# A change to a kernel

A Trainium2 kernel in raw Bass. Each change is traced through the code before it is run; then its result is given, and at the end why.

## The inputs

From the reference program:

~~~python
D_MODEL = 1024
BATCH = 1
SEQ = 1024
DEPTH = 1
GRID_W = 64
CTX_LEN = 256
D_MIX = 1024
D_FOURIER = 256
N_FOURIER_GROUPS = 4
FOURIER_GROUP = D_FOURIER // N_FOURIER_GROUPS
HEAD_DIM = 64
N_NA_HEADS = 12
D_NA = N_NA_HEADS * HEAD_DIM
NA_ROWS_MAX = 8
NA_COLS = 16
ROPE_THETA = 10000.0
N_GROUPS = 4
EXPERTS_PER_GROUP = 8
N_EXPERTS = N_GROUPS * EXPERTS_PER_GROUP
TOP_K = 2
D_EXPERT = 512
MOE_BLOCK = 128
N_MOD = 6
D_IN_PROJ = D_FOURIER + 3 * D_NA
EPS = 1e-6
kernel_name = "hymba_fnet_natten_hmoe_dit"
_drawn_inputs = setup_inputs
def setup_inputs(seed: int = 0) -> dict:
    key = jax.random.key(seed)
    ks = jax.random.split(key, 20)
    f32 = jnp.float32
    nrm = lambda k, shape, s: jax.random.normal(k, shape, f32) * s
    return {
        "x": nrm(ks[0], (BATCH, SEQ, D_MODEL), 1.0),
        "c": nrm(ks[1], (BATCH, D_MODEL), 1.0),
        "ctx": nrm(ks[2], (BATCH, CTX_LEN, D_MODEL), 1.0),
        "c_ctx": nrm(ks[3], (D_MODEL,), 1.0),
        "w_ada": nrm(ks[4], (DEPTH, D_MODEL, N_MOD * D_MODEL), 0.5 * D_MODEL ** -0.5),
        "b_ada": nrm(ks[5], (DEPTH, N_MOD * D_MODEL), 0.02),
        "g_norm1": 1.0 + nrm(ks[6], (DEPTH, D_MODEL), 0.05),
        "w_in": nrm(ks[7], (DEPTH, D_MODEL, D_IN_PROJ), D_MODEL ** -0.5),
        "w_fmix": nrm(ks[8], (DEPTH, D_FOURIER, D_FOURIER), D_FOURIER ** -0.5),
        "rpb": nrm(ks[9], (DEPTH, N_NA_HEADS, 2 * NA_ROWS_MAX - 1, 2 * NA_COLS - 1), 0.2),
        "g_out": 1.0 + nrm(ks[10], (DEPTH, D_MIX), 0.05),
        "w_out": nrm(ks[11], (DEPTH, D_MIX, D_MODEL), D_MIX ** -0.5),
        "g_norm2": 1.0 + nrm(ks[12], (DEPTH, D_MODEL), 0.05),
        "w_router_group": nrm(ks[13], (DEPTH, D_MODEL, N_GROUPS), D_MODEL ** -0.5),
        "w_router_expert": nrm(ks[14], (DEPTH, D_MODEL, N_EXPERTS), D_MODEL ** -0.5),
        "w_gate": nrm(ks[15], (DEPTH, N_EXPERTS, D_MODEL, D_EXPERT), D_MODEL ** -0.5),
        "w_up": nrm(ks[16], (DEPTH, N_EXPERTS, D_MODEL, D_EXPERT), D_MODEL ** -0.5),
        "w_down": nrm(ks[17], (DEPTH, N_EXPERTS, D_EXPERT, D_MODEL), D_EXPERT ** -0.5),
        "g_final": 1.0 + nrm(ks[18], (D_MODEL,), 0.05),
    }
def setup_inputs(seed=0):
    import zlib
    import numpy as np
    out = dict(_drawn_inputs(seed))
    spreads = {}
    factors = {'g_norm1': 3.441, 'rpb': 3.594, 'g_out': 3.268, 'g_norm2': 2.883}
    for name, (base, spread) in spreads.items():
        noise = np.random.default_rng([zlib.crc32(name.encode()), seed]).standard_normal(out[name].shape)
        drawn = base * np.exp(spread * noise) if base else spread * noise
        out[name] = __import__('jax').numpy.asarray(drawn.astype(out[name].dtype))
    for name, factor in factors.items():
        out[name] = (out[name] * factor).astype(out[name].dtype)
    return out
~~~

## The kernel

This version passes the check below. Parts that the changes do not touch are left out, as marked.

~~~python
from contextlib import ExitStack
import numpy as np
import concourse.bass as bass
from concourse import mybir
F32 = mybir.dt.float32
F32R = mybir.dt.float32r
BF16 = mybir.dt.bfloat16
I32 = mybir.dt.int32
ALU = mybir.AluOpType
ACT = mybir.ActivationFunctionType
AX = mybir.AxisListType
P = 128
D = 1024
KD = D // P
N = 1024
NT = N // P
L = 256
GW = 64
HD = 64
NH = 12
HP = NH // 2
DF = 256
DN = NH * HD
# ... lines 24 to 34 left out
LOC = max(max(n) for n in NEAR)
KEYS = LOC + L
# ... lines 37 to 39 left out
QUAD = 32
GROUPS = P // QUAD
BLOCKS = 3
CAP = BLOCKS * QUAD
SLICE = D // GROUPS
ES = DE // GROUPS
OVB = (2 * N) // (CAP + 1)
RC = 241
# ... lines 48 to 53 stand in the diff
WO_FIRST = 20
LISTED = 27
AWAKE_HEADS, AWAKE_SCORES = 16, 12
AWAKE_COLUMNS, AWAKE_TOKENS = 5, 20
AWAKE_SUMS, AWAKE_MIX, AWAKE_CHOICE, AWAKE_RANK, AWAKE_LIST, AWAKE_ROWS = 4, 3, 14, 12, 24, 30
DIRECT, SUMMED = (0, 2, 4, 7), (1, 3, 5, 6)
EARLY_CHOICE = 5
# ... lines 61 to 63 left out
    def __init__(self, engine, sem, base=0):
        self.engine, self.sem, self.base, self.n = engine, sem, base, 0
# ... lines 66 to 80 left out
        self.before, self.route_c = d["before"], d["route_c"]
class Mem:
    def __init__(self, nc, stack):
        self.nc, self.stack = nc, stack
    def sb(self, name, shape, dt=F32):
        return self.stack.enter_context(self.nc.sbuf_tensor(name, shape, dt))
    def ps(self, name, shape, dt=F32):
        return self.stack.enter_context(self.nc.psum_tensor(name, shape, dt))
    def sem(self, name):
        return self.stack.enter_context(self.nc.semaphore(name))
def halves_of(x):
    return x.rearrange("p (c n) -> p c n", c=2)
def first_tiles(nc, m, a, s):
    with ExitStack() as stack:
        t = Mem(nc, stack)
# ... lines 96 to 99 left out
        part = t.sb("part", [P, 2, KD])
# ... lines 101 to 243 left out
def load_pair(sp, a, s, hp):
    sp.dma_start(s.heads[hp % 2], a.qk_rows[hp]).then_inc(s.qk_in[hp % 2], 16)
def near_keys(i):
    half, j = tile_order()[i]
# ... lines 248 to 257 left out
def project(nc, m, a, s):
# ... lines 259 to 261 left out
    with ExitStack() as stack:
# ... lines 263 to 274 left out
        acc = [s.home[:, b * D:(b + 1) * D] for b in range(2)]
# ... lines 276 to 280 left out
        half, quarter = N // 2, N // 4
# ... lines 282 to 325 left out
        with nc.Block(no_gpsimd_drain=True) as block:
            @block.sync
            def _(sp):
# ... lines 329 to 337 left out
                def store_keys(p):
                    sp.wait_ge(moved, FIRST[QC0 + p + 1] - FIRST[1])
                    sp.dma_start(a.qk_rows[p][:, 3 * N:3 * N + L], kcon[p % 2]).then_inc(context_out[p % 2], 16)
# ... lines 341 to 378 left out
                sp.wait_ge(plain_out, 16 * HP)
                for w in range(2):
                    sp.wait_ge(turned_out[w], 16 * HP)
                    sp.wait_ge(context_out[w], 16 * (HP // 2))
# ... lines 383 to 388 left out
            def _(pool):
# ... lines 390 to 400 left out
                for i in range(2):
                    pool.memset(s.first_bias[i][:, LOC:LOC + L], 0.0).then_inc(folded[0], 1)
                pool.wait_ge(folded[0], FOLDS + 2)
            @block.scalar
            def _(act):
# ... lines 406 to 450 left out
                def key(p, g):
                    m = FIRST[QC0 + p] + 2 + g
                    act.wait_ge(done, m + 1)
                    if g == 2:
# ... lines 455 to 458 left out
                        act.activation(kcon[p % 2], p_a[m % 3][:, 0:L], ACT.Copy).then_inc(moved, 1)
# ... lines 460 to 538 left out
                act.wait_ge(roped[1], HP)
# ... lines 540 to 545 left out
            def _(dve):
# ... lines 547 to 559 left out
                def lows(g, halves=(0, 1)):
                    for r in halves:
                        part = (slice(None), slice(4 * r, 4 * r + 4), slice(g * 256, (g + 1) * 256))
                        dve.wait_ge(x_high, 2 * g + r + 1)
                        dve.tensor_tensor(s.x_low[part], s.mod[:, 4 * r:4 * r + 4, :], s.x_high[part], ALU.subtract).then_inc(x_low, 1)
# ... lines 565 to 672 left out
            def _(pe):
# ... lines 674 to 700 left out
                def part(c, k, x, n0, n1):
                    first = (k % 4) * 256
                    return half_chunk(s, x, 2 * c + k // 4)[:, first + n0:first + n1]
# ... lines 704 to 783 left out
                for p in range(HP):
# ... lines 785 to 791 left out
                    channels(c, 4, 1, slice(N, N + L))
# ... lines 793 to 804 left out
def attention(nc, m, a, s):
    TILES = tile_order()
    STEPS = HP * NT
    with ExitStack() as stack:
        t = Mem(nc, stack)
        head = lambda b, first, n: s.heads[b][:, first:first + n]
        qp, qr, kr = ([head(b, w * N, N) for b in range(2)] for w in range(3))
        kc = [head(b, 3 * N, L) for b in range(2)]
        square, last_square, scrap = s.raw[1][:, 0:512], s.raw[1][:, 512:512 + P], s.raw[1][:, 1023:1024]
        vh, table = s.vh, s.low_home[:, 0:NT * N].rearrange("p (i n) -> p i n", i=NT)
        SPLIT_AT = {2 * NT + 6 * i: i for i in range(EARLY)}
        STORE_AT = {2 * NT + 2: 0, 3 * NT + 2: 1, 4 * NT + 2: 2, 4 * NT + 6: 3}
        prob = [t.sb(f"prob{b}", [P, 2, KEYS]) for b in range(2)]
        TURNS = 10 * P
        probt = [t.sb(f"probt{b}", [P, TURNS + P]) for b in range(2)]
        top, rsum, rinv = ([s.raw[1][:, first + 16 * b:first + 16 * b + 2] for b in range(2)] for first in (768, 800, 832))
        spread = [s.spread[:, b * P:(b + 1) * P] for b in range(2)]
        p_s = t.ps("p_s", [P, 4 * 512])
        p_t = s.p_turn
        p_o = t.ps("p_o", [P, 512])
        v_in, tab_in, zeroed, c_in = s.v_in, [t.sem(f"tab_in{g}") for g in range(2)], t.sem("zeroed"), t.sem("c_in3")
# ... lines 826 to 828 left out
        def turned_keys(h, k, half, j):
# ... lines 830 to 832 left out
            return (k * P, P) if k < 2 else (L + sum(group[:k - 2]), group[k - 2])
# ... lines 834 to 840 left out
        with nc.Block(no_gpsimd_drain=True) as block:
            @block.sync
            def _(sp):
                def tables(hp, i):
                    load_bias(sp, a, table[:, i, :], hp, i, tab_in[i // 4])
                sp.dma_start(s.vctx[:], a.v_rows[N:N + L, :].rearrange("(c p) n -> p c n", p=P)).then_inc(c_in, 16)
# ... lines 847 to 849 left out
                for n in range(STEPS):
                    hp, i = divmod(n, NT)
                    if hp + 1 < HP:
                        sp.wait_ge(biased, 2 * max(n + 1, 3))
                        tables(hp + 1, i)
                    if i == 0 and 0 < hp and hp + 1 < HP:
                        load_pair(sp, a, s, hp + 1)
                    if i in (3, 5, 7) and hp + 1 < HP:
# ... lines 858 to 862 left out
                    if NT <= n < NT + EARLY:
                        k = MIX_ORDER[n - NT]
                        sp.dma_start(s.wo_raw[n - NT], a.w_out[k * P:(k + 1) * P, :]).then_inc(s.wo_in, 16)
                    if n == STEPS - NT + 2:
                        for k in range(EARLY, KD):
                            sp.dma_start(s.wo_raw[k], a.w_out[MIX_ORDER[k] * P:(MIX_ORDER[k] + 1) * P, :]).then_inc(s.wo_in, 16)
            @block.gpsimd
            def _(pool):
                pool.memset(table[:, :, LOC:LOC + L], 0.0).then_inc(zeroed, 1)
                pool.memset(s.acc, 0.0).then_inc(zeroed, 1)
                pool.wait_ge(zeroed, 2)
                def add_squares(hp, g):
# ... lines 875 to 878 left out
                    part = s.acc.rearrange("p (h n) -> p h n", h=2)[:, :, 2 * g * P:2 * (g + 1) * P]
                    pool.tensor_tensor(part, part, square.rearrange("p (h n) -> p h n", h=2), ALU.add).then_inc(summed, 1)
# ... lines 881 to 886 left out
                pool.wait_ge(squared, 2 * HP + 2)
                pool.wait_ge(summed, 2 * HP)
                part = late_tiles(s.acc)
                pool.tensor_tensor(part, part, square[:, 0:2 * P].rearrange("p (h n) -> p h n", h=2), ALU.add).then_inc(summed, 1)
                pool.wait_ge(summed, 2 * HP + 1)
            @block.scalar
            def _(act):
# ... lines 894 to 898 left out
                def square_pair(hp, g):
                    u = 2 * hp + g
                    part = nat_part(hp, g)
# ... lines 902 to 904 left out
                    act.activation(square.rearrange("p (h n) -> p h n", h=2), part, ACT.Square).then_inc(squared, 1)
                def split(i):
                    act.wait_ge(s.wo_in, 16 * EARLY)
                    k = MIX_ORDER[i]
                    act.activation(s.wo_high[i][:], s.wo_raw[i], ACT.Copy, scale=s.vcol[:, 80 + k:81 + k]).then_inc(s.half_high, 1)
                for n in range(STEPS + 2):
# ... lines 911 to 924 left out
                    if n == STEPS - NT + 3:
                        act.wait_ge(normed, STEPS - NT + 1)
                        for b in range(2):
                            act.activation(s.first_high[:, 3 * b:3 * b + 3, :], s.nat[:, 3 * b:3 * b + 3, 0:P], ACT.Copy).then_inc(first_split, 1)
                    if n == STEPS:
                        act.activation(scrap, s.ones[:, 0:1], ACT.Sqrt)
                        act.wait_ge(normed, STEPS - 2)
                        act.wait_ge(summed, 2 * HP)
                        act.activation(square[:, 0:2 * P].rearrange("p (h n) -> p h n", h=2), late_tiles(s.nat[:, HP - 1, :]), ACT.Square).then_inc(squared, 1)
# ... lines 934 to 940 left out
            def _(dve):
# ... lines 942 to 967 left out
                def invert(n):
                    dve.wait_ge(exped, 2 * n + 2)
                    c.step(dve.reciprocal(rinv[n % 2][:], rsum[n % 2][:]))
                    dve.tensor_copy(spread[n % 2].rearrange("p (h d) -> p h d", h=2),
                                    rinv[n % 2][:].unsqueeze(2).to_broadcast([P, 2, HD])).then_inc(inverted, 1)
# ... lines 973 to 983 left out
                def add_last(n):
                    hp, i, half, j = spots(n)
                    nat, acc = s.nat[:, hp, i * P:(i + 1) * P], s.acc[:, i * P:(i + 1) * P]
                    dve.wait_ge(normed, n + 1)
                    dve.wait_ge(summed, 2 * HP - 1)
                    c.step(dve.tensor_tensor(last_square, nat, nat, ALU.mult))
                    dve.tensor_tensor(acc, acc, last_square, ALU.add).then_inc(last_squares, 1)
                def first_low():
                    for b in range(2):
                        part = slice(3 * b, 3 * b + 3)
# ... lines 994 to 1014 left out
            def _(pe):
# ... lines 1016 to 1060 left out
                def weigh(n):
# ... lines 1062 to 1069 left out
                    if n == 0:
                        pe.wait_ge(c_in, 16)
                    for k in range(5):
                        for h in range(2):
# ... lines 1074 to 1078 left out
                            else:
                                far = k - 3 if h == 0 else k
                                v = s.vctx[:, far, hp * P + h * HD:hp * P + (h + 1) * HD]
# ... lines 1082 to 1084 left out
                def sums(*tiles):
                    for i in tiles:
                        pe.matmul(s.group_sums[:, i:i + 1], s.acc[:, i * P:(i + 1) * P], s.ones[:, 0:1], start=True, stop=True)
                for n in range(STEPS + 2):
# ... lines 1089 to 1096 left out
                    if n == STEPS:
                        pe.wait_ge(pt_dve, STEPS)
                        pe.wait_ge(summed, 2 * HP)
                        sums(0, 4, 1)
                sums(5)
                pe.wait_ge(summed, 2 * HP + 1)
# ... lines 1103 to 1110 left out
def mix_and_route(nc, m, a, s):
    with ExitStack() as stack:
        t = Mem(nc, stack)
        home = lambda first, n: s.arena[:, first * 512:(first + n) * 512]
        gate1, scale2, shift2 = s.raw[1][:, 0:D], s.raw[1][:, D:2 * D], home(18, 2)
        xt = [s.raw[2][:, b * D:(b + 1) * D].rearrange("p (k n) -> p k n", k=KD) for b in range(2)]
        xrow, gated = [home(12 + 2 * b, 2) for b in range(2)], home(16, 2)
        one_e, rk, total = (keep_part(s, n) for n in ("one_e", "rk", "total"))
        f_first = [t.sb(n, [P, KD - HP, P], F32R) for n in ("f_high", "f_low")]
        nt_odd = [t.sb(n, [P, KD, P], F32R) for n in ("nt_high", "nt_low")]
        wr = t.sb("wr", [P, KD, NG + NE])
        wrs, pair = t.sb("wrs", [P, KD, P // 2]), t.sb("pair", [P, NG + NE])
        before, ones_b = t.sb("before", [P, P], BF16), t.sb("ones_b", [P, P], BF16)
        consts = t.sb("route_c", [P, RC])
        desc, iota, digits = consts[:, 0:NT * EPG].rearrange("p (i e) -> p i e", i=NT), consts[:, 64:64 + P], consts[:, 192:224]
        junk = t.sb("junk4", [P, D], BF16)
# ... lines 1127 to 1134 left out
        p_r = t.ps("p_r", [P, 512])
        c_in, x_in = s.const_in, s.x_in
        split_high, split_low = t.sem("split_high"), t.sem("split_low")
# ... lines 1138 to 1143 stand in the diff
        chosen, placed, exps_in, exps = t.sem("chosen"), t.sem("placed"), t.sem("exps_in"), t.sem("exps")
        coded, matched, listed_ok = t.sem("coded"), t.sem("matched"), t.sem("listed_ok")
        small = lambda name, *shape: t.sb(name, [P, *shape])
# ... lines 1147 to 1159 left out
        def rows(w, n, i0, i1):
            if n % 2 == 1:
                return nt_odd[w][:, i0:i1, :]
            if i0 >= HP:
                return f_first[w][:, i0 - HP:i1 - HP, :]
            return (s.first_high, s.first_low)[w][:, i0:i1, :]
# ... lines 1166 to 1169 left out
        with nc.Block(no_gpsimd_drain=True) as block:
            @block.sync
            def _(sp):
                def latents(i):
                    if i >= EARLY:
                        sp.wait_ge(s.half_low, WO_FIRST + i + 1)
                    sp.dma_start(s.x1[:, i, :], a.x_perm[i * P:(i + 1) * P, :]).then_inc(x_in[i % 2], 16)
                def row(j, dst):
                    sp.dma_start(dst, a.vec_rows[j:j + 1, :].to_broadcast([P, D])).then_inc(s.first_in, 16)
# ... lines 1179 to 1183 left out
                sp.dma_start(consts[:], a.route_c).then_inc(c_in, 16)
                sp.dma_start(before[:], a.before.bitcast(BF16)).then_inc(c_in, 16)
                sp.dma_start(wr[:], a.w_router.rearrange("(k p) n -> p k n", p=P)).then_inc(c_in, 16)
                for i in range(1, NT):
                    if i >= 2:
                        sp.wait_ge(x_in[i % 2], 16 * (i // 2 + 1))
                    latents(i)
# ... lines 1191 to 1202 stand in the diff
                load_chunk(sp, a, s.raw[2], s.loaded[1], 0, 1)
            @block.gpsimd
            def _(pool):
# ... lines 1206 to 1212 left out
                pool.wait_ge(c_in, 48)
                c.step(pool.tensor_tensor(wrs[:, :, 0:NG + NE], wr[:], s.scale2[:].unsqueeze(2).to_broadcast([P, KD, NG + NE]), ALU.mult))
                pool.wait_ge(chosen, 4)
                for d in range(2):
                    pool.tensor_tensor(code[:, :, d, :], one_e.rearrange("p (k e) -> p k e", e=NE),
                                       digits[:, 2 * NT * d:2 * NT * (d + 1)].unsqueeze(2).to_broadcast([P, 2 * NT, NE]), ALU.mult).then_inc(coded, 1)
# ... lines 1219 to 1225 left out
            def _(act):
                def nat_part(n, b):
                    return s.nat[:, 3 * b:3 * b + 3, n * P:(n + 1) * P]
                def high(n):
                    if n >= 2:
                        act.wait_ge(mixed, n - 1)
                    for b in range(2):
                        act.activation(rows(0, n, 3 * b, 3 * b + 3), nat_part(n, b), ACT.Copy).then_inc(split_high, 1)
                def high_f(n):
                    act.wait_ge(scaled, n + 2)
                    if n >= 2:
                        act.wait_ge(mixed, n - 1)
                    act.activation(rows(0, n, HP, KD), s.fout[:, :, n * P:(n + 1) * P], ACT.Copy).then_inc(split_high, 1)
                def split(i):
                    k = MIX_ORDER[i]
                    act.wait_ge(s.wo_in, 16 * KD)
                    act.activation(s.wo_high[i][:], s.wo_raw[i], ACT.Copy, scale=s.vcol[:, 80 + k:81 + k]).then_inc(s.half_high, 1)
# ... lines 1243 to 1292 left out
            def _(dve):
# ... lines 1294 to 1296 left out
                def group_sums():
                    ts(ss[:, 1, :], s.group_sums[:, 0:NT], 1.0 / DN, None, ALU.mult).then_inc(sums_ok, 1)
# ... lines 1299 to 1305 left out
                def scale_f(n):
                    dve.wait_ge(turned, run_f(n))
                    f = s.fout[:, :, n * P:(n + 1) * P]
                    tt(f, f, p_r[:, 0:P].unsqueeze(1).to_broadcast([P, 2, P]), ALU.mult).then_inc(scaled, 1)
                def low(n):
                    for b in range(2):
                        dve.wait_ge(split_high, 3 * n + b - 1)
                        tt(rows(1, n, 3 * b, 3 * b + 3), s.nat[:, 3 * b:3 * b + 3, n * P:(n + 1) * P],
                           rows(0, n, 3 * b, 3 * b + 3), ALU.subtract).then_inc(split_low, 1)
                def low_f(n):
                    dve.wait_ge(split_high, 3 * n + 1)
                    tt(rows(1, n, HP, KD), s.fout[:, :, n * P:(n + 1) * P], rows(0, n, HP, KD), ALU.subtract).then_inc(split_low, 1)
                def split(i):
                    k = MIX_ORDER[i]
                    dve.wait_ge(s.half_high, WO_FIRST + i + 1)
                    stt(s.wo_low[i][:], s.wo_raw[i], s.vcol[:, 80 + k:81 + k], s.wo_high[i][:], ALU.mult, ALU.subtract).then_inc(s.half_low, 1)
                def residual(n):
                    dve.wait_ge(mixed, n + 1)
# ... lines 1324 to 1333 left out
                def residual_last():
                    n = NT - 1
                    dve.wait_ge(x_in[n % 2], 16 * (n // 2 + 2))
                    for h in range(2):
                        w = slice(h * 512, (h + 1) * 512)
                        x1 = s.x1[:, n, w]
                        dve.wait_ge(mixed, NT + h)
# ... lines 1341 to 1397 left out
                def choose_experts(t):
# ... lines 1399 to 1404 left out
                    tt(both[:, t, :].rearrange("p i (g e) -> p i g e", g=NG), goh[:, t].unsqueeze(3).to_broadcast([P, n, NG, EPG]),
                       esum[:, t].unsqueeze(2).to_broadcast([P, n, NG, EPG]), ALU.mult).then_inc(chosen, 1)
# ... lines 1407 to 1420 left out
                early, late = slice(0, EARLY_CHOICE), slice(EARLY_CHOICE, NT)
                for n in range(NT):
# ... lines 1423 to 1446 left out
                    if n == EARLY_CHOICE:
                        dve.wait_ge(c_in, 48)
                        choose_group(early)
                dve.wait_ge(logits, NT + 1)
                take_logits(late)
                choose_group(late)
                in_group(late)
                choose_experts(late)
                halves = one_e.rearrange("p (k n) -> p k n", k=2)
                dve.wait_ge(scaled_last, 2)
                for k in range(2):
                    step(tt(halves[:, k].rearrange("p (i g e) -> p i g e", i=NT, g=NG), goh[:].unsqueeze(3).to_broadcast([P, NT, NG, EPG]),
                            eoh[:, k].unsqueeze(2).to_broadcast([P, NT, NG, EPG]), ALU.mult))
                dve.sem_inc(chosen, 1)
                dve.wait_ge(placed, 1)
                step(tt(pick.rearrange("p (k i) e -> p k (i e)", k=2), halves, p_r[:, 0:NT * NE].unsqueeze(1).to_broadcast([P, 2, NT * NE]), ALU.mult))
                step(dve.tensor_reduce(rk, pick, AX.X, ALU.add))
                dve.wait_ge(h_out[0], 16 * NT // 2)
                for u in range(0, 2 * NT, 4):
                    tt(match[:, u:u + 4, :], iota.unsqueeze(1).to_broadcast([P, 4, P]), rk[:, u:u + 4].unsqueeze(2).to_broadcast([P, 4, P]),
# ... lines 1467 to 1473 left out
                step(ts(wrap[:], digits1, float(GROUPS), float(GROUPS * N), ALU.mult, ALU.add))
                stt(listed[:, 0, :], digits0, -float(GROUPS * P), wrap[:], ALU.mult, ALU.add).then_inc(listed_ok, 1)
                step(stt(rowf[:], digits0, -float(GROUPS * P), wrap[:], ALU.mult, ALU.add))
                step(stt(wrap[:], digits2, float(GROUPS * N), rowf[:], ALU.mult, ALU.add))
                ts(listed[:, 1, :], wrap[:], float(GROUPS * N), None, ALU.add).then_inc(listed_ok, 1)
# ... lines 1479 to 1494 left out
            def _(pe):
                def turn_f(n):
                    pe.wait_ge(scaled, n + 1)
                    pe.transpose(p_r[:, 0:P], ratio[:, n:n + 1].to_broadcast([P, P]), s.ident[:]).then_inc(turned, 1)
                def part(n, h, i):
                    w = slice(h * 512, (h + 1) * 512)
                    return products(pe, p_y[n % 2][:, h, :], rows(0, n, i, i + 1)[:, 0, :], rows(1, n, i, i + 1)[:, 0, :],
                                    s.wo_high[i][:, w], s.wo_low[i][:, w], start=(i == 0), stop=(i == KD - 1))
# ... lines 1503 to 1518 stand in the diff
                        for i in range(HP, KD):
                            if n == 0 and h == 0:
                                pe.wait_ge(s.half_low, WO_FIRST + i + 1)
                            last = part(n, h, i)
                        if n == NT - 1 and h == 0:
                            last.then_inc(mixed, 1)
                    last.then_inc(mixed, 1)
# ... lines 1526 to 1546 left out
                def route_shift():
                    pe.wait_ge(pool_ok, 6)
                    for k in range(KD):
                        last = pe.matmul(p_l[:, NT * 36:(NT + 1) * 36], s.shift2[:, k:k + 1].to_broadcast([P, P]), wr[:, k, :],
# ... lines 1551 to 1595 left out
                for w in range(2):
                    pe.wait_ge(listed_ok, w + 1)
                    for b in range(BLOCKS):
                        for g in range(GROUPS):
                            last = pe.matmul(p_spread[w][g * QUAD:(g + 1) * QUAD, b * NE:(b + 1) * NE], s.ident[:, b * QUAD:(b + 1) * QUAD], listed[:, w, :],
# ... lines 1601 to 1606 left out
def gather(pool, a, s, n, b):
    slices = a.h_rows.rearrange("n (g d) -> (n g) d", g=GROUPS)
    pool.indirect_dma_start(s.xg[n % 2][:, b * SLICE:(b + 1) * SLICE], None, slices, bass.IndirectOffsetOnAxis(ap=s.token[:, b, n:n + 1], axis=0),
                            bounds_check=GROUPS * N - 1, oob_is_err=False).then_inc(s.gathered[n % 2], 16)
# ... lines 1611 to 1615 left out
    c.step(dve.scalar_tensor_tensor(token, rowf, 2.0 * N, wrap, ALU.add, ALU.add))
    c.step(dve.tensor_scalar(row, rowf, 2.0 * N, None, ALU.add))
class ExpertTiles:
    def __init__(self, t, s):
# ... lines 1620 to 1626 stand in the diff
        self.x_whole = s.keep.rearrange("p (k q) -> p k q", k=KD)
        self.h_whole = s.silu5.rearrange("p (k q) -> p k q", k=KE)
        self.consts = t.sb("route_c5", [P, RC])
# ... lines 1630 to 1638 left out
        self.gate2, self.gate2_slices = t.sb("gate2_rows", [P, D]), t.sb("gate2_slices", [P, SLICE])
class OverTables:
# ... lines 1641 to 1675 left out
    def owners(self, pool, c, s):
        tt, ts, now, other = pool.tensor_tensor, pool.tensor_scalar, self.upto, self.spent
        ends = self.wide[0:1, 0:OVB * NE].rearrange("p (b e) -> p b e", b=OVB)
        c.step(tt(ends, now[0:1, :].unsqueeze(1).to_broadcast([1, OVB, NE]), self.iota[0:1, 0:OVB].unsqueeze(2).to_broadcast([1, OVB, NE]), ALU.subtract))
# ... lines 1680 to 1684 left out
    def starts(self, pool, c):
        U, tt = 2 * NT, pool.tensor_tensor
        pick = self.wide[:, 0:U * NE].rearrange("p (u e) -> p u e", u=U)
        c.step(tt(pick, self.one_e.rearrange("p (u e) -> p u e", u=U), self.first.unsqueeze(1).to_broadcast([P, U, NE]), ALU.mult))
# ... lines 1689 to 1694 left out
    def blocks(self, pool, c):
# ... lines 1696 to 1701 left out
        c.step(tt(hit, self.start.unsqueeze(2).to_broadcast([P, U, OVB]), self.iota[:, 0:OVB].unsqueeze(1).to_broadcast([P, U, OVB]), ALU.subtract))
        c.step(ts(hit, hit, 0.0, None, ALU.is_equal))
        for d in range(2):
            c.step(tt(self.code[:, :, d, :], hit, self.digits[d].unsqueeze(2).to_broadcast([P, U, OVB]), ALU.mult))
# ... lines 1706 to 1710 left out
class ExpertSems:
    def __init__(self, t, s):
        self.loaded, self.gathered, self.used = s.loaded, s.gathered, t.sem("used")
# ... lines 1714 to 1718 left out
def load_chunk(sp, a, raw, loaded, e, j):
    if j < 4:
        src = (a.w_gate, a.w_up)[j // 2][e].rearrange("(p k) n -> p k n", p=P)[:, 4 * (j % 2):4 * (j % 2) + 4, :]
    else:
        src = a.w_down[e].rearrange("(p k) n -> p k n", p=P)[:, 2 * (j - 4):2 * (j - 4) + 2, :]
    sp.dma_start(raw[:, :].rearrange("p (k n) -> p k n", k=src.shape[1]), src).then_inc(loaded, 16)
def every(x, k, count):
    return x.rearrange("p (q k) -> p k q", k=count)[:, k, :]
def part_order():
    order = []
    for n in range(NE + 1):
        order += [(n, c) for c in range(2) if n < NE] + [(n - 1, 2)] * (n >= 1)
    return order, {part: i for i, part in enumerate(order)}
def part_chunks(c):
    return (4, 5) if c == 2 else (c, c + 2)
# ... lines 1734 to 1737 left out
def experts(nc, a, s):
    with ExitStack() as stack:
        t = Mem(nc, stack)
# ... lines 1741 to 1743 left out
def main_experts(nc, a, s, x, q, spare, last):
    loaded, used, gathered, scattered = q.loaded, q.used, q.gathered, q.scattered
    x_turned, silu_ok, h_ok, h_turned, y_made, y_ok = q.x_turned, q.silu_ok, q.h_ok, q.h_turned, q.y_made, q.y_ok
# ... lines 1747 to 1753 stand in the diff
    silu, h = (v[:, 0:BLOCKS * ES].rearrange("p (b e) -> p b e", b=BLOCKS) for v in (x.silu, x.h))
    quad = lambda g: slice(g * QUAD, (g + 1) * QUAD)
    def used_by(n, c):
        return place[n, c] + 1
    with nc.Block() as block:
# ... lines 1759 to 1774 stand in the diff
            sp.wait_ge(used, used_by(NE - 2, 2))
            for b in range(2):
                sp.wait_ge(scattered[b], 16 * BLOCKS * ((NE - 1 - b) // 2 + (NE - 1 - b) % 2))
            last.first_rows(sp, last.a_in)
            sp.wait_ge(used, len(order))
# ... lines 1780 to 1782 left out
        def _(pool):
            y_slices = a.y_rows.rearrange("n (g d) -> (n g) d", g=GROUPS)
            def scatter(n):
                for b in range(BLOCKS):
                    pool.wait_ge(y_ok, BLOCKS * n + b + 1)
                    pool.indirect_dma_start(y_slices, bass.IndirectOffsetOnAxis(ap=s.row[:, b, n:n + 1], axis=0),
                                            x.y[n % 2][:, b * SLICE:(b + 1) * SLICE], None,
                                            bounds_check=2 * GROUPS * N - 1, oob_is_err=False).then_inc(scattered[n % 2], 16)
# ... lines 1791 to 1793 left out
            for n in range(NE):
# ... lines 1795 to 1797 left out
                if n == 1:
                    pool.wait_ge(c_in, SLICES_IN)
# ... lines 1800 to 1816 left out
                if n + 2 < NE:
                    for b in range(1, BLOCKS):
                        pool.wait_ge(used, used_by(n, b - 1))
# ... lines 1820 to 1830 left out
        def _(act):
            for n in range(NE):
                act.wait_ge(used, used_by(n, 1))
# ... lines 1834 to 1840 left out
        def _(dve):
            c = s.chain.on(dve)
            def turn_x(n):
                dve.wait_ge(gathered[n % 2], 16 * BLOCKS * (n // 2 + 1))
                if n >= 2:
                    dve.wait_ge(used, used_by(n - 2, 1))
                dve.transpose(x.xt[n % 2][:].rearrange("p k b q -> p k (b q)").rearrange("p k (b q) -> p k b q", b=BLOCKS),
                              x.xg[n % 2][:, 0:BLOCKS * SLICE].rearrange("p (b q k) -> p k b q", b=BLOCKS, k=KD)).then_inc(x_turned, 1)
            def hidden(n):
# ... lines 1850 to 1854 left out
                if n >= 2:
                    dve.wait_ge(used, used_by(n - 2, 2))
                dve.transpose(x.ht[n % 2][:], h.rearrange("p b (q k) -> p k b q", k=KE)).then_inc(h_turned, 1)
            def move_y(n):
                if n == 0:
                    dve.wait_ge(c_in, SLICES_IN)
                for b in range(BLOCKS):
                    if b == BLOCKS - 1:
                        dve.wait_ge(used, used_by(n, 2))
# ... lines 1864 to 1867 left out
                    dve.tensor_tensor(x.y[n % 2][:, b * SLICE:(b + 1) * SLICE], sums[:, b, :], x.gate2_slices[:], ALU.mult).then_inc(y_ok, 1)
# ... lines 1869 to 1880 left out
            dve.wait_ge(c_in, ROWS_IN)
# ... lines 1882 to 1884 left out
        def _(pe):
            stay_awake(pe, x.p_hl[:, 0, :], s.ident[:], AWAKE_ROWS)
            def first_layer(n):
# ... lines 1888 to 1890 left out
                for c in range(2):
                    i = place[n, c]
                    pe.wait_ge(loaded[i % SLOTS], 32 * (i // SLOTS + 1))
# ... lines 1894 to 1900 left out
                    last.then_inc(used, 1)
            def second_layer(n):
# ... lines 1903 to 1906 left out
                pe.wait_ge(loaded[i % SLOTS], 32 * (i // SLOTS + 1))
                weights = x.slots[i % SLOTS].rearrange("p (k n) -> p k n", k=KE)
                for b in range(BLOCKS):
# ... lines 1910 to 1913 left out
                    last.then_inc(used if b == BLOCKS - 1 else y_made, 1)
# ... lines 1915 to 1928 left out
def spare_blocks(t, a, s, x, q):
# ... lines 1930 to 1972 left out
    def scalar(act, count):
        def body(n):
            act.wait_ge(q.x_turned, n + NE + 1)
            act.activation(x.x_whole, x.p_x[:], ACT.Copy).then_inc(q.x_copied, 1)
            act.wait_ge(q.used, n * 3 + PARTS + 1)
# ... lines 1978 to 1981 left out
    def vector(dve, count):
        def body(n):
            dve.wait_ge(q.silu_ok, n + NE + 1)
            dve.wait_ge(q.used, n * 3 + PARTS + 2)
            dve.tensor_tensor(x.h, x.silu, x.p_u[:], ALU.mult).then_inc(q.h_ok, 1)
            dve.wait_ge(q.used, n * 3 + PARTS + 3)
# ... lines 1988 to 1990 left out
    def tensor(pe, count):
        def body(n):
# ... lines 1993 to 1997 left out
            for j in range(4):
                pe.wait_ge(q.loaded[j // 2], (n + USES + 1) * 32)
# ... lines 2000 to 2003 left out
                if j % 2 == 1:
                    last.then_inc(q.used, 1)
# ... lines 2006 to 2010 left out
            for j in (4, 5):
                pe.wait_ge(q.loaded[j // 2], (n + USES + 1) * 32)
# ... lines 2013 to 2017 left out
            last.then_inc(q.used, 1)
# ... lines 2019 to 2021 left out
def finish(t, a, s, x, q):
    last = Buffers()
# ... lines 2024 to 2027 left out
    eps, half = t.sb("eps6", [P, 2]), t.sb("half6", [P, NT])
# ... lines 2029 to 2038 left out
        last = SUM_ORDER[NT - 1]
# ... lines 2040 to 2101 left out
    def vector(dve):
# ... lines 2103 to 2111 left out
        def norm(i):
            part = slice(i, i + 1)
# ... lines 2114 to 2148 left out
        for h, w in enumerate((left, right)):
            stt(s.x1[:, 6, w], banks[6][:, h, :], rstd[:, 6:7], gains[:, w], ALU.mult, ALU.mult).then_inc(scaled, 1)
    last.a_in, last.first_rows, last.diagonals = a_in, first_rows, diagonals
    last.sync, last.gpsimd, last.tensor, last.scalar, last.vector = sync, gpsimd, tensor, scalar, vector
    return last
def build(nc, arrays, out):
# ... lines 2155 to 2159 left out
    a.v_rows = nc.dram_tensor("v_rows", (N + L, DN), F32).ap()
    a.vec_rows = nc.dram_tensor("vec_rows", (4, D), F32).ap()
    a.qk_rows = nc.dram_tensor("qk_rows", (HP, P, 3 * N + L), F32).ap()
    with ExitStack() as stack:
        m = Mem(nc, stack)
# ... lines 2165 to 2177 left out
        s.loaded, s.gathered = [m.sem(f"loaded{j}") for j in range(SLOTS)], [m.sem(f"gathered{b}") for b in range(2)]
        s.raw_all = m.sb("raw", [P, RING * CHUNK])[:]
        s.raw = [s.raw_all[:, r * CHUNK:(r + 1) * CHUNK] for r in range(RING)]
        flat = s.x1[:].rearrange("p a b -> p (a b)")
        s.heads = [flat[:, (1 - b) * 4 * D:(1 - b) * 4 * D + 3 * N + L] for b in range(2)]
# ... lines 2183 to 2189 left out
        with ExitStack() as begin:
            b = Mem(nc, begin)
            s.cond = b.sb("cond", [P, 2 * KD])
            s.mod, s.home = b.sb("mod", [P, KD, 2 * P]), b.sb("home", [P, CHUNK])
            s.x_high, s.x_low = (b.sb(n, [P, KD, N + L], F32R) for n in ("tokens_high", "tokens_low"))
            s.w_high2, s.w_low2 = (b.sb(n, [P, WHALVES, CHUNK // 2], F32R) for n in ("half_high", "half_low"))
# ... lines 2196 to 2200 left out
            project(nc, b, a, s)
        s.arena = m.sb("arena", [P, KD * (N + L)])
        with ExitStack() as shared:
            early = Mem(nc, shared)
# ... lines 2205 to 2210 stand in the diff
        s.token, s.row = (keep_part(s, n).bitcast(I32).rearrange("p (b e) -> p b e", b=BLOCKS) for n in ("token", "row"))
        with ExitStack() as mixer:
            mm = Mem(nc, mixer)
            s.nat = s.arena[:, 0:HP * N].rearrange("p (k n) -> p k n", k=HP)
            s.wo_raw = [s.arena[:, (HP + i) * D:(HP + i + 1) * D] for i in range(EARLY)] + [s.x1[:, i, :] for i in range(EARLY, KD)]
            s.acc = mm.sb("acc", [P, N])[:]
            s.first_high, s.first_low = (mm.sb(n, [P, HP, P], F32R) for n in ("first_high", "first_low"))
            s.p_turn = mm.ps("p_turn", [P, 3 * 512])
            s.group_sums = s.p_turn[:, 3 * 512 - 2 * NT:3 * 512]
            with ExitStack() as heads:
                hh = Mem(nc, heads)
                s.vctx, s.low_home = hh.sb("vctx", [P, 2, DN]), hh.sb("low_home", [P, NT * N + L])
                s.spread = s.low_home[:, NT * N:NT * N + L]
                attention(nc, hh, a, s)
            for half, n in ((s.wo_high, "wo_high"), (s.wo_low, "wo_low")):
                half += [mm.sb(f"{n}{i}", [P, D], F32R) for i in range(EARLY, KD)]
            mix_and_route(nc, mm, a, s)
        experts(nc, a, s)
def query_order(x):
    g = x.reshape(2, QR, 4, QC, *x.shape[1:]).swapaxes(1, 2)
    return np.ascontiguousarray(g[:, :, ::-1, ::-1].reshape(x.shape))
def grid_order(x):
# ... lines 2233 to 2235 left out
def weight_chunks(w_in):
    qk = w_in[:, DF:DF + 2 * DN].reshape(-1, 2 * NH, HD)[:, :, HEAD_ORDER].reshape(-1, 2, HP, P)
    values = [w_in[:, DF + 2 * DN + 256 * t:DF + 2 * DN + 256 * (t + 1)] for t in range(DN // 256)]
    pairs = [qk[:, :, p].reshape(-1, 2 * P) for p in range(HP)]
    chunks = np.stack(values + pairs + [w_in[:, 0:DF]])
    return np.ascontiguousarray(chunks.reshape(-1, KD, P, 256).transpose(0, 2, 1, 3))
def tile_order():
    return [(half, j) for j in range(4) for half in range(2)]
def bias_tiles(rpb):
    out = np.zeros((NH, NT, P, LOC), np.float32)
    for i, (h, j) in enumerate(tile_order()):
# ... lines 2247 to 2256 left out
def shape_constants():
# ... lines 2258 to 2268 left out
    half = HD // 4
# ... lines 2270 to 2284 left out
    r[:, 240] = np.arange(P) // QUAD
# ... lines 2286 to 2315 left out
~~~

## The check

Each version is built for the chip and then run in the instruction-level simulator with its race detector on. The run must end, and the outputs must be finite and agree with the reference within bounds. A version can fail by a data race, a semaphore race, a deadlock, NaN or inf, wrong values, a read of memory that it has not written, or a refusal by the build. The simulator fills memory that was never written with NaN and refuses most reads of bytes that still belong to an earlier tile.

## Change 1, to the kernel above

~~~diff
--- before.py
+++ after.py
@@ -48,6 +48,7 @@
 CHUNKS, CHUNK = 6, 2048
 RING = 4
 SLOTS = 8
+FIRST_SLOT = 5
 WHALVES = 3
 MIX_ORDER = [2, 3, 4, 5, 6, 7, 0, 1]
 EARLY = 4
@@ -1138,6 +1139,7 @@
         pool_ok, sums_ok, rooted, scaled = t.sem("pool_ok4"), t.sem("sums_ok4"), t.sem("rooted4"), t.sem("scaled4")
         turned, t_act, t_dve = t.sem("turned4"), t.sem("t_act4"), t.sem("t_dve4")
         mixed, added, scaled2 = t.sem("mixed"), t.sem("added"), t.sem("scaled5")
+        wo_freed = t.sem("wo_freed")
         scaled_last = t.sem("scaled_last")
         routed, moved_l = t.sem("routed"), t.sem("moved_l")
         logits, h_out = t.sem("logits"), [t.sem(f"h_out{b}") for b in range(2)]
@@ -1191,12 +1193,17 @@
                 load_chunk(sp, a, s.raw[0], s.loaded[0], 0, 0)
                 sp.wait_ge(split_low, 3 * NT - 2)
                 load_chunk(sp, a, s.raw[3], s.loaded[1], 0, 3)
-                sp.wait_ge(mixed, NT + 1)
                 load_chunk(sp, a, s.late_raw[0], s.loaded[2], 1, 0)
                 load_chunk(sp, a, s.late_raw[1], s.loaded[2], 1, 2)
-                for w, (e, chunks) in enumerate(((1, (1, 3)), (0, (4, 5)))):
-                    for c, j in enumerate(chunks):
-                        load_chunk(sp, a, s.ahead[:, w, c * CHUNK:(c + 1) * CHUNK], s.loaded[3 + w], e, j)
+                for c in range(2):
+                    sp.wait_ge(wo_freed, c + 1)
+                    for w, (e, chunks) in enumerate(((1, (1, 3)), (0, (4, 5)))):
+                        load_chunk(sp, a, s.ahead[:, w, c * CHUNK:(c + 1) * CHUNK], s.loaded[3 + w], e, chunks[c])
+                sp.wait_ge(mixed, NT + 1)
+                for i in range(FIRST_SLOT, SLOTS):
+                    n, c = part_order()[0][i]
+                    for w, j in enumerate(part_chunks(c)):
+                        load_chunk(sp, a, s.last_slots[i - FIRST_SLOT][:, w * CHUNK:(w + 1) * CHUNK], s.loaded[i], n, j)
                 sp.wait_ge(scaled_last, 1)
                 load_chunk(sp, a, s.raw[1], s.loaded[0], 0, 2)
                 sp.wait_ge(logits, NT + 1)
@@ -1503,16 +1510,18 @@
                 def mix_na(n):
                     if n >= 2:
                         pe.wait_ge(added, 2 * (n - 2) + 1)
-                    for i0, i1 in ((0, 3), (3, HP)):
+                    for i0, i1 in ((0, 3), (3, HP)) if n < NT - 1 else ((0, 2), (2, 4), (4, HP)):
                         if n == 0 and i0 == 3:
                             turn_f(0)
                         if n >= 1:
-                            pe.wait_ge(split_low, 3 * n + i0 // 3 - 1)
+                            pe.wait_ge(split_low, 3 * n + (i1 - 1) // 3 - 1)
                         for h in range(2):
                             for i in range(i0, i1):
                                 if n == 0 and h == 0:
                                     pe.wait_ge(s.half_low, WO_FIRST + i + 1)
-                                part(n, h, i)
+                                last = part(n, h, i)
+                        if n == NT - 1 and i1 <= EARLY:
+                            last.then_inc(wo_freed, 1)
                 def mix_f(n):
                     pe.wait_ge(split_low, 3 * n + 1)
                     for h in range(2):
@@ -1620,7 +1629,7 @@
         self.raw = s.raw + s.late_raw
         self.slots = [s.raw_all[:, 0:2 * CHUNK], s.raw_all[:, 2 * CHUNK:4 * CHUNK], s.late_all]
         self.slots += [s.ahead[:, w, :] for w in range(2)]
-        self.slots += [t.sb(f"slot{i}", [P, 2 * CHUNK])[:] for i in range(len(self.slots), SLOTS)]
+        self.slots += [t.sb(f"slot{i}", [P, 2 * CHUNK])[:] for i in range(FIRST_SLOT, SLOTS)]
         self.xg, self.y, self.silu, self.h = s.xg, s.y5, s.silu5, s.h5
         self.xt = [t.sb(f"xt{b}", [P, KD, BLOCKS, QUAD]) for b in range(2)]
         self.ht = [t.sb(f"ht{b}", [P, KE, BLOCKS, QUAD]) for b in range(2)]
@@ -1747,7 +1756,6 @@
     c_in, over_ready, over_listed = s.const_in, q.over_ready, q.over_listed
     over = OverTables(s, x)
     order, place = part_order()
-    PRELOADED = 5
     SLICES_IN, ROWS_IN = 128, 160
     gate_up = x.p_layers[:, 0:BLOCKS, 0:2 * ES].rearrange("p b (w e) -> p b w e", w=2)
     sums = x.p_layers[:, BLOCKS:2 * BLOCKS, 0:SLICE]
@@ -1759,16 +1767,14 @@
         @block.sync
         def _(sp):
             sp.dma_start(x.consts[:], a.route_c).then_inc(c_in, 16)
+            for g in range(GROUPS):
+                sp.dma_start(x.gate2_slices[quad(g), :], a.vec_rows[3:4, g * SLICE:(g + 1) * SLICE].to_broadcast([QUAD, SLICE])).then_inc(c_in, 16)
             for i, (n, c) in enumerate(order):
-                if i < PRELOADED:
+                if i < SLOTS:
                     continue
-                if i >= SLOTS:
-                    sp.wait_ge(used, i - SLOTS + 1)
+                sp.wait_ge(used, i - SLOTS + 1)
                 for w, j in enumerate(part_chunks(c)):
                     load_chunk(sp, a, x.slots[i % SLOTS][:, w * CHUNK:(w + 1) * CHUNK], loaded[i % SLOTS], n, j)
-                if i == PRELOADED:
-                    for g in range(GROUPS):
-                        sp.dma_start(x.gate2_slices[quad(g), :], a.vec_rows[3:4, g * SLICE:(g + 1) * SLICE].to_broadcast([QUAD, SLICE])).then_inc(c_in, 16)
             sp.dma_start(x.gate2[:], a.vec_rows[3:4, :].to_broadcast([P, D])).then_inc(c_in, 16)
             sp.wait_ge(over_listed, 1)
             sp.dma_start(x.over_work[:], a.g_final.to_broadcast([P, D])).then_inc(c_in, 16)
@@ -2205,6 +2211,9 @@
             w_high, w_low = ([early.sb(f"{n}{j}", [P, CHUNK], F32R) for j in range(EARLY // 2)] for n in ("w_high", "w_low"))
             s.wo_high, s.wo_low = ([w[i // 2][:, (i % 2) * D:(i % 2 + 1) * D] for i in range(EARLY)] for w in (w_high, w_low))
         s.ahead = m.sb("ahead", [P, 2, 2 * CHUNK])
+        with ExitStack() as later:
+            late = Mem(nc, later)
+            s.last_slots = [late.sb(f"early_slot{i}", [P, 2 * CHUNK])[:] for i in range(FIRST_SLOT, SLOTS)]
         part = lambda first, n: s.arena[:, first * 512:(first + n) * 512]
         s.xg, s.late_raw, s.late_all = [part(0, 2), part(2, 2)], [part(4, 4), part(8, 4)], part(4, 8)
         s.y5, s.silu5, s.h5, s.keep = [part(12, 2), part(14, 2)], part(16, 1), part(17, 1), part(18, 2)
~~~

### Trace

1. The diff, in order.
 - `FIRST_SLOT = 5` is new.
 - `wo_freed` is a new semaphore in `mix_and_route`.
 - SP there: `late_raw` loads move ahead of the `mixed` wait. `ahead` loads go column by column behind `wo_freed`. Slots 5 to 7 load early through `s.last_slots`, on `loaded[5..7]`.
 - `mix_na`: for n = 7, channels run in three ranges, and two of them increment `wo_freed`.
 - `ExpertTiles.slots` counts from `FIRST_SLOT`; `PRELOADED` goes.
 - Expert SP: the loop skips i < 8, and the `gate2_slices` loads move up.
 - `build`: three `early_slot` tensors are allocated and released after `s.ahead`.

2. `late_raw`. Units are 512 floats, so `part(4,4)` and `part(8,4)` cover arena elements 2048 to 6143, which are `nat` rows k = 2 to 5. Could ACT or DVE still read `nat`? The wait left in front is `split_low` >= 3*8-2 = 22. The increments are one from `low_f(0)` (the PE waits `3*n+1` = 1 in `mix_f(0)`), then three for each n = 1..7, so 1 + 21 = 22, the full count. DVE `low(7)` is thus complete. ACT's copies of `nat` precede through `split_high`, on which `low` waits. The PE reads `rows(...)`, never `nat`. `xrow`, `gated` and `scale2` start at unit 12 or higher. The old `mixed` wait was not needed for these bytes by any printed access. Lines 1127 to 1134 are left out and may name other views.

3. `ahead` over the early weights. `s.ahead` is allocated after `shared` is left, so it starts where `w_high0` was. The tuple builds `w_high` before `w_low`, with 8 KiB per piece: w_high0 at 0, w_high1 at 8, w_low0 at 16, w_low1 at 24 KiB. `ahead[:, w, c*CHUNK:...]` is at 16w + 8c KiB. c = 0 covers w_high0 and w_low0, hence `wo_high[0,1]` and `wo_low[0,1]`. c = 1 covers indices 2 and 3. Each pair matches a channel range of the PE.

4. `mix_na` by hand.
 - n = 0: ranges (0,3),(3,6) as before, with `turn_f(0)` at 3.
 - n = 1: waits 3 + 2//3 - 1 = 2 and 3 + 5//3 - 1 = 3, the old values.
 - n = 7: (0,2) waits 21 + 0 - 1 = 20. (2,4) waits 21 + 3//3 - 1 = 21, needed for i = 3 in the second half. (4,6) waits 21.

 `i1 <= EARLY` holds for 2 and 4, so `wo_freed` receives exactly two increments. Each sits on the last matmul of h = 1, after the same channels of h = 0.

 Is a completion there enough for the earlier reads? The Trainium skill's TensorE page says matmuls start and complete in program order, so tiles 0 to 6 and h = 0 are done too. `mix_f` reads only i = 6 and 7, so its place relative to `mix_na(7)` does not matter. The DVE and ACT uses of `wo_*[0..3]` precede the PE through `half_low`.

5. Does the changed order of products break accumulation? `p_y[n % 2][:, h, :]` is 512 fp32 per h, one bank each. Per h, i still runs 0,1,2,3,4,5,6,7 with start at 0 and stop at 7. Interleaving h already existed between ranges, and a start in one bank clears no bits of the other.

6. Chunk contents. c = 0 loads expert 1 chunk 1 and expert 0 chunk 4; c = 1 loads chunks 3 and 5. Slot 3 is thus (1,3) of expert 1 and slot 4 (4,5) of expert 0, 32 on each of `loaded[3]` and `loaded[4]`. The order list is (0,0),(0,1),(1,0),(1,1),(0,2),(2,0),(2,1),(1,2). For i = 5, 6, 7 the loop loads (2: 0,2), (2: 1,3), (1: 4,5), as the old loop did.

7. Where do the early slots lie? Let B be the end of `s.ahead`; they cover B to B+48 KiB. Mixer tensors from B: acc 4 (to 4), first_high 3 (7), first_low 3 (10). `heads` is released before the mix. wo_high4..7 take 16 (26), wo_low4..7 take 16 (42). Then f_high 1 and f_low 1 (44), nt_high 4 (48), nt_low from 48 on. The third slot ends exactly where `nt_low` begins; `wr`, `pair`, `consts` and the routing tensors lie beyond.

8. Are the overwritten ones dead? The loads follow `mixed` >= NT + 1 = 9. Increments: n = 0..6 give 7, n = 7 gives one at h = 0 and one at the end, 9 in all. The ninth is the last product, so every PE read of `first_*`, `wo_*`, `f_first` and `nt_odd` is complete. DVE and ACT accesses to them lie behind `split_low`, `split_high` and `half_low`, which the PE waited on. `acc` was last read by `sums` in the attention block. No later printed line of routing touches `nt_odd` or `wo_*`.

9. Does the expert stage read the same bytes? In `ExpertTiles`, `slot5` to `slot7` are the first `t.sb` calls, in a stack opened after the mixer is released, with no printed `m.sb` in between. They land at B, B+16, B+32. Lines 1741 to 1743 are left out; an allocation there would shift them. The data is written through `early_slot` and read through `slot`, a new handle over the same bytes. Using a handle after its stack is left already occurs with `w_high` under `s.ahead`. Reading what a different handle wrote has no printed precedent, though the bytes themselves are written. This stays the largest uncertainty.

10. Expert waits. PE needs `loaded[5]` >= 32 for i = 5 and gets 32 from the early loads. i = 8 waits `used` >= 1 and refills slot 0; i = 13 waits `used` >= 6 and refills slot 5, raising `loaded[5]` to 64. For i = 5..7 the old loop had no `used` wait, so none vanished.

11. `gate2_slices`: `const_in` stands at 48 after mixing, consts bring 64, four slices 128 = `SLICES_IN`, then two rows 160 = `ROWS_IN`. The tensor is its own, and its source `vec_rows` was written long before. Printed waits use only the full sums.

12. Progress and space. SP waits on `wo_freed`, which the PE raises before `mixed` reaches 9, where SP stopped anyway. Nothing in the PE's tile 7 depends on the loads SP now holds behind it. The 48 KiB above `ahead` fits, since the expert stage holds the same 48 KiB plus more.

13. Weighing: no fault follows from the printed lines. The riskiest new access is the early write of slots 5 to 7 over `wo_*`, `f_first` and `nt_high`, closed by `sp.wait_ge(mixed, NT + 1)` and the sum ending at exactly 48 KiB. A residual risk lies in the changed handle and the omitted lines, so the forecast is a pass.

Verdict before the run: it passes the check (chance of passing: 82 in 100).

### Result

The version read memory that it had not written, or went out of bounds.

~~~text
RuntimeError: Attempt to read data for sbuf tensor slot5 (id: 107) accessed memory that's potentially conflicting with
  - early_slot5 (line 87, 
~~~

## Trying a fix

Step 9's handle risk is the fault. The message is cut after `early_slot5 (line 87,`; `slot5`, id 107, is the reading tensor, `early_slot5` the earlier owner. The added `s.last_slots` loads wrote the bytes; the expert stage must read all three slots through those handles, with their range reserved.

~~~diff
--- before.py
+++ after.py
@@ -1630,5 +1630,5 @@
         self.slots = [s.raw_all[:, 0:2 * CHUNK], s.raw_all[:, 2 * CHUNK:4 * CHUNK], s.late_all]
         self.slots += [s.ahead[:, w, :] for w in range(2)]
-        self.slots += [t.sb(f"slot{i}", [P, 2 * CHUNK])[:] for i in range(FIRST_SLOT, SLOTS)]
+        self.slots += s.last_slots
         self.xg, self.y, self.silu, self.h = s.xg, s.y5, s.silu5, s.h5
         self.xt = [t.sb(f"xt{b}", [P, KD, BLOCKS, QUAD]) for b in range(2)]
@@ -2235,4 +2235,6 @@
                 half += [mm.sb(f"{n}{i}", [P, D], F32R) for i in range(EARLY, KD)]
             mix_and_route(nc, mm, a, s)
+        for i in range(FIRST_SLOT, SLOTS):
+            m.sb(f"slot{i}", [P, 2 * CHUNK])
         experts(nc, a, s)
 def query_order(x):
~~~

Early and later loads and PE reads of slots 5 to 7 now share one handle each. The three unused `slot` tensors start directly after `s.ahead` and reserve the same 48 KiB, whatever the expert stage allocates first; the total is unchanged. `w_high`, used under `s.ahead` after its release, is the precedent. Counts stay. Remaining risk: a left-out line that names slot memory otherwise, or a hidden race. A pass is likely. Chance of passing: 86 in 100.

The patched version passed the check.

The run confirms that reads through the handles that were loaded satisfy the check; the patched version was not run on a chip. By the printed sizes the addresses, loads and waits stay as in the failing version, so the patch quiets the check rather than changing what the program does. It gives up no part of the change. Moving the reservation into `build` was not tested apart from the use of `s.last_slots`.

## Why change 1 failed

The deciding rule is in the check's statement: most reads of bytes that still belong to an earlier tile are refused. Before the change, slots 5 to 7 were loaded and read through the tensors that `ExpertTiles` allocated, so writer and reader agreed.

A chip has no handles. If `slot5` takes the address of `early_slot5`, as the printed sizes and the overlap suggest, the data is right and only the checker objects; not run.

The trace in hindsight. Step 9 reached the place and let it go, resting on "the bytes themselves are written". The check asks who owns the bytes as well as whether they were written.

The comparison with `w_high` under `s.ahead` supports using a handle after its stack is left, not reading through another one. The weights are written and read through `w_high`, and the later chunks are loaded and read through `s.ahead`. Each reader uses its own writer's handle; the patched version relies on that.

Step 10 listed i = 13 as the refill of slot 5 without noting that it is the first write through `slot5`, after the read for i = 5. Step 13 then named the overwriting of mixer tensors as the riskiest access, though `sp.wait_ge(mixed, NT + 1)` orders it. Its statement that "no fault follows from the printed lines" is false: the two allocations, the skipped loads and the rule in the check's statement are all printed. The recounted sums of steps 7, 8 and 11 (48 KiB, 9 and 128) hold.

Two details of the trace are wrong and do not bear on the failure. Step 2 places `scale2` in the arena, but it is `s.raw[1][:, D:2 * D]`; the view at unit 18 is `shift2`, so no view that step 2 meant to clear overlaps `late_raw`. Step 8 counts `split_high` among the semaphores that the PE waited on. The printed PE waits are on `split_low` and `half_low`; the ACT copies are covered because DVE waits on `split_high` before it raises `split_low`.

To carry over. When a load is hoisted into a stage before its buffer is allocated, check that the first read uses the same tensor that the load wrote. Most reads through a second allocation over the same bytes, before anything is written through that allocation, are refused by this check even if address, contents and semaphores all agree.
